# A change to a kernel

A Trainium2 kernel in Tile for eight cores. Each change is traced through the code before it is run; then its result is given, and at the end why.

## The inputs

From the reference program:

~~~python
D_MODEL = 2048
BATCH = 1
SEQ = 512
DEPTH = 1
MEM_LEN = 256
ROPE_THETA = 500000.0
EPS = 1e-6
Q_BLOCK = 128
NEG = -1e30
NSA_HEADS = 16
NSA_KV_HEADS = 4
NSA_HPG = NSA_HEADS // NSA_KV_HEADS
NSA_DK = 96
NSA_DV = 64
NSA_ROT = NSA_DK // 4
CMP_BLOCK = 32
CMP_STRIDE = 16
SEL_BLOCK = 64
SEL_TOPK = 16
WINDOW = 512
MLA_HEADS = 16
MLA_NOPE = 64
MLA_ROPE = 32
MLA_DV = 64
MLA_Q_RANK = 512
MLA_KV_RANK = 256
XA_HEADS = 4
XA_DIM = 128
D_FF = 4 * D_MODEL
SPLITS = (NSA_HEADS * NSA_DK,
          NSA_KV_HEADS * NSA_DK, NSA_KV_HEADS * NSA_DV,
          NSA_KV_HEADS * NSA_DK, NSA_KV_HEADS * NSA_DV,
          NSA_KV_HEADS * NSA_DK, NSA_KV_HEADS * NSA_DV,
          NSA_HEADS * 3,
          MLA_Q_RANK, MLA_KV_RANK, MLA_ROPE,
          D_MODEL, D_MODEL)
D_IN = (NSA_HEADS * NSA_DK + 3 * NSA_KV_HEADS * (NSA_DK + NSA_DV) + NSA_HEADS * 3
        + MLA_Q_RANK + MLA_KV_RANK + MLA_ROPE + 2 * D_MODEL)
kernel_name = 'hybrid_nsa_mla_gated_block'
~~~

The reference program's inputs, by name, type and shape, before any split over the cores:

~~~text
x: bfloat16 [1, 512, 2048]
mem: bfloat16 [1, 256, 2048]
g_mix: bfloat16 [1, 2048]
w_in: bfloat16 [1, 2048, 8400]
cmp_pos_k: bfloat16 [1, 32, 96]
cmp_w1_k: bfloat16 [1, 3072, 96]
cmp_w2_k: bfloat16 [1, 96, 96]
cmp_pos_v: bfloat16 [1, 32, 64]
cmp_w1_v: bfloat16 [1, 2048, 64]
cmp_w2_v: bfloat16 [1, 64, 64]
mla_g_q: bfloat16 [1, 512]
mla_w_uq: bfloat16 [1, 512, 1536]
mla_g_kv: bfloat16 [1, 256]
mla_w_uk: bfloat16 [1, 256, 1024]
mla_w_uv: bfloat16 [1, 256, 1024]
w_o_nsa: bfloat16 [1, 1024, 2048]
w_o_mla: bfloat16 [1, 1024, 2048]
w_out: bfloat16 [1, 2048, 2048]
g_xattn: bfloat16 [1, 2048]
g_mem: bfloat16 [1, 2048]
xa_wq: bfloat16 [1, 2048, 512]
xa_wkv: bfloat16 [1, 2048, 1024]
xa_wo: bfloat16 [1, 512, 2048]
g_mlp: bfloat16 [1, 2048]
w_ff1: bfloat16 [1, 2048, 8192]
w_ff2: bfloat16 [1, 8192, 2048]
g_final: bfloat16 [2048]
~~~

## The kernel

This version passes the check below. Parts that the changes do not touch are left out, as marked.

~~~python
import numpy as np
import ml_dtypes
import concourse.bass as bass
from concourse import mybir
BF = mybir.dt.bfloat16
HF = mybir.dt.float16
F32 = mybir.dt.float32
AF = mybir.ActivationFunctionType
ALU = mybir.AluOpType
AX = mybir.AxisListType
C8 = ("core_a", "core_b", "hbm")
EPS = 1e-6
NEG = -1e30
D = 2048
def input_shard_spec():
    return {
# ... lines 17 to 19 left out
        "xa_wq": (None, C8, None),
        "xa_wo": (None, None, C8),
# ... lines 22 to 25 left out
        "w_ff2": (None, C8, None),
# ... lines 27 to 29 left out
def _tables():
    p = np.arange(128)
    bf = []
    ident = np.eye(128, dtype=np.float32)
# ... lines 34 to 36 left out
    for tt in range(4):
# ... lines 38 to 46 left out
    bf = np.concatenate([ident, mask, cmask.reshape(128, 124), w, sel8, ones], 1)
    def rope(dim):
# ... lines 49 to 51 left out
        cc = np.concatenate([c, c], 1).reshape(4, 128, dim).transpose(1, 0, 2)
        ss = np.concatenate([-s, s], 1).reshape(4, 128, dim).transpose(1, 0, 2)
        return cc.reshape(128, -1), ss.reshape(128, -1)
# ... lines 55 to 60 left out
def kernel(tc, ins, outs):
    nc = tc.nc
    V, S, T, SY = nc.vector, nc.scalar, nc.tensor, nc.sync
    out = outs[0]
    pid = nc.partition_id()
    grp = pid // 2
    bft, ft = _tables()
    bfd = nc.inline_tensor(bft, name="ctab_bf")
    fd = nc.inline_tensor(ft, name="ctab_f")
    from contextlib import ExitStack
# ... lines 71 to 86 stand in the diff
            n = 1
            for d in shape:
                n *= d
            e = 2 if dt == F32 else 1
            v = t[0:p, off // 2:off // 2 + n * e]
            if dt != HF:
                v = v.bitcast(dt)
            if len(shape) > 1:
                names = [f"a{i}" for i in range(len(shape))]
                v = v.rearrange("p (" + " ".join(names) + ") -> p " + " ".join(names), **dict(zip(names, shape)))
            return v
        o_all = [P_.tile([128, 8, 2, 256], HF, name=f"oall{h}") for h in range(2)]
        mx_all = [P_.tile([128, 8, 2, 256], HF, name=f"mxall{h}") for h in range(2)]
        h2_all = [P_.tile([128, 8, 516], BF, name=f"h2all{h}") for h in range(2)]
        rs_rcv = [P_.tile([128, 2, 256], BF, name=f"rsrcv{h}") for h in range(2)]
        of = [t[:].rearrange("p a b c -> p (a b c)") for t in o_all]
        mf = [t[:].rearrange("p a b c -> p (a b c)") for t in mx_all]
        hf = [t[:].rearrange("p a b -> p (a b)") for t in h2_all]
        kv_all = [f[:, 0:3840].bitcast(HF).rearrange("p (t r c) -> p t r c", t=2, r=8) for f in hf]
        cg_all = [f[:, 0:3392].bitcast(F32).rearrange("p (t r c) -> p t r c", t=2, r=8) for f in mf]
        q_rcv = [f[:, 0:2064].bitcast(F32).rearrange("p (r c) -> p r c", r=8) for f in of]
        ox_all = [f[:, 2064:3088].rearrange("p (r c) -> p r c", r=8) for f in of]
        oxs = [f[:, 3604:3732] for f in of]
# ... lines 110 to 120 stand in the diff
        xh = sub(R1, 0, [16, 512])
        wg = sub(R1, 16 * KB, [16, 512], BF)
        memT = sub(R1, 0, [16, 256])
# ... lines 124 to 132 stand in the diff
            for d in shape:
                n *= d
# ... lines 135 to 144 stand in the diff
        u = r2([768], F32)
# ... lines 146 to 152 stand in the diff
        mask = cb[:, 128:256]
        cmask = cb[:, 256:380].rearrange("p (t n) -> p t n", t=4)
        wsel = cb[:, 380:620]
        sel8 = cb[0:8, 620:748]
        ones1 = cb[:, 748:749]
# ... lines 158 to 160 left out
        sbt = cf[:, 320:448].rearrange("p (t c) -> p t c", t=4)
        valid = cf[:, 448:449]
        gsum = cf[:, 449:577]
        identh = P_.tile([128, 128], HF, name="identh")
        sg = P_.tile([128, 4, 512], HF, name="sg")
# ... lines 166 to 181 stand in the diff
        gfin = P_.tile([8, 256], BF, name="gfin")
        r2s = P_.tile([128, 4], F32, name="r2s")
        gT = P_.tile([128, 48], F32, name="gT")
        rp = P_.tile([128, 4], F32, name="rp")
        E1s = ExitStack()
        E1 = E1s.enter_context(tc.sbuf_pool(name="early", bufs=1))
        E2 = E1s.enter_context(tc.sbuf_pool(name="early2", bufs=2))
        x = ins["x"][0]
# ... lines 190 to 195 stand in the diff
        w_uk = E1.tile([128, 2, 128], BF, name="w_uk")
        w_uv = E1.tile([128, 2, 128], BF, name="w_uv")
        w2k = E1.tile([96, 96], BF, name="w2k")
        w2v = E1.tile([64, 64], BF, name="w2v")
        pk = E1.tile([32, 96], BF, name="pk")
        pv = E1.tile([32, 64], BF, name="pv")
        xo = E1.tile([128, 4, 256], BF, name="xo")
        ld = SY.dma_start
        def load_x(tt):
            ld(out=xt[tt], in_=x[tt * 128:(tt + 1) * 128, :])
# ... lines 206 to 208 left out
        ld(out=cb[:], in_=bfd[:])
        ld(out=g42[0:16, :], in_=rows(ins["g_mix"][0]))
        load_x(1)
        ld(out=a1a[:, :, 0:240], in_=wcols(pid * 240 + 1536, 240))
        ld(out=a1a[:, :, 240:346], in_=wcols(pid * 106 + 3456, 106))
        load_x(2)
        load_x(3)
        ld(out=g42[16:32, :], in_=rows(ins["g_mem"][0]))
        ld(out=g42[32:34, :], in_=rows(ins["g_xattn"][0]))
        ld(out=g42[34:36, :], in_=rows(ins["g_mlp"][0]))
        ld(out=a1q, in_=wcols(pid * 192, 192))
        ld(out=cf[:], in_=fd[:])
        ld(out=gB[:, 0:512], in_=ins["mla_g_q"][:, :].to_broadcast([128, 512]))
        ld(out=gB[:, 512:768], in_=ins["mla_g_kv"][:, :].to_broadcast([128, 256]))
        ld(out=w_uq[:], in_=ins["mla_w_uq"][0].rearrange("(k p) c -> p k c", p=128))
        ld(out=w_uk[:], in_=ins["mla_w_uk"][0].rearrange("(k p) c -> p k c", p=128))
        ld(out=w_uv[:], in_=ins["mla_w_uv"][0].rearrange("(k p) c -> p k c", p=128))
        ld(out=pk[:], in_=ins["cmp_pos_k"][0])
        ld(out=pv[:], in_=ins["cmp_pos_v"][0])
        ld(out=w2k[:], in_=ins["cmp_w2_k"][0])
        ld(out=w2v[:], in_=ins["cmp_w2_v"][0])
# ... lines 230 to 241 stand in the diff
            cc.wait_inc(s, 16, acquire=[acq])
        V.tensor_copy(identh[:], ident)
        onesf = E1.tile([128, 128], F32, name="onesf")
        V.memset(onesf[:], 1.0)
        rb = E1.tile([128, 512], F32, name="rb")
        tp = tps(BF)
        T.transpose(tp[:, 0:16], g42[0:16, :], ident[0:16, 0:16])
        V.tensor_copy(gT[:, 0:16], tp[:, 0:16])
# ... lines 250 to 263 left out
        def rms_rows(t, n, junk):
            ss = SM.tile([128, 1], F32, tag="ss", name="ss")
            S.activation(junk, t.bitcast(BF), AF.Square, accum_out=ss[:])
            r = SM.tile([128, 1], F32, tag="rs", name="rs")
            V.tensor_scalar(r[:], ss[:], n * EPS, None, ALU.add)
            rsqrt(r[:], 1)
            return r
# ... lines 271 to 278 stand in the diff
                V.tensor_tensor(dst[:, b * 8:b * 8 + nv, col0:col0 + 128], tv[:, 0:nv, :],
                                gT[:, gcol + b * 8:gcol + b * 8 + nv].unsqueeze(2).to_broadcast([128, nv, 128]), ALU.mult)
                for k in range(nv, 8):
                    S.activation(dst[:, b * 8 + k, col0:col0 + 128], tv[:, k, :], AF.Identity,
                                 scale=gT[:, gcol + b * 8 + k:gcol + b * 8 + k + 1])
        def rope(x3, c3, s3, half, shape):
            ta = E2.tile(shape, F32, tag="ropea", name="ropea")
            tb = E2.tile(shape, F32, tag="ropeb", name="ropeb")
            V.tensor_tensor(ta[:], x3, c3, ALU.mult)
            V.tensor_tensor(tb[:, :, :, 0:half], x3[:, :, :, half:2 * half], s3[:, :, :, 0:half], ALU.mult)
            V.tensor_tensor(tb[:, :, :, half:2 * half], x3[:, :, :, 0:half], s3[:, :, :, half:2 * half], ALU.mult)
# ... lines 290 to 296 stand in the diff
            p2 = SM.tile([128, 1], F32, tag="p2", name="p2")
            V.tensor_scalar(p2[:].bitcast(I32), r[:].bitcast(I32), 23, 23, ALU.arith_shift_right, ALU.arith_shift_left)
            V.tensor_scalar(xt[tt], xt[tt], p2[:], None, ALU.mult)
            ip = SM.tile([128, 1], F32, tag="ip2", name="ip2")
            V.tensor_scalar(ip[:].bitcast(I32), p2[:].bitcast(I32), -1.0, float(0x7F000000), ALU.mult, ALU.add)
            V.tensor_scalar(rp[:, tt:tt + 1], r[:], ip[:], None, ALU.mult)
        def x_stage(h):
# ... lines 304 to 306 left out
            for b in range(4):
                tp = tps(BF)
                tv = tp[:].rearrange("p (k t c) -> p k t c", k=4, t=2)
                for t in range(2):
                    for k in range(4):
                        T.transpose(tv[:, k, t, :], xt[2 * h + t][:, (b * 4 + k) * 128:(b * 4 + k + 1) * 128], ident)
                for k in range(4):
                    kk_ = b * 4 + k
                    gk = gT[:, kk_:kk_ + 1]
                    S.activation(xh[:, kk_, hs], tp[:, k * 256:(k + 1) * 256], AF.Identity, scale=gk)
                    V.scalar_tensor_tensor(xl[:, kk_, hs], tp[:, k * 256:(k + 1) * 256], gk, xh[:, kk_, hs], ALU.mult, ALU.subtract)
# ... lines 318 to 324 stand in the diff
                S.activation(cgs[h][:, t, :], ps[:, 240:346], AF.Identity, scale=rp[:, tt:tt + 1])
                V.tensor_scalar(kvs[h][:, t, :], ps[:, 0:240], rp[:, tt:tt + 1], None, ALU.mult)
            send(cg_all[h], cgs[h], cg_all[h], repeat="R p t c -> S p t R c")
# ... lines 328 to 337 stand in the diff
                V.tensor_scalar(qn[:, t], ps[:, 0:192].rearrange("p (h c) -> p h c", h=2), rp[:, tt:tt + 1], SC, ALU.mult, ALU.mult)
# ... lines 339 to 347 stand in the diff
                    T.transpose(tv[:, hh, t, :], qn16[:, t, hh, :], identh[:])
            S.copy(qT[:, :, h * 256:(h + 1) * 256], tp[0:96, 0:512].rearrange("p (h c) -> p h c", h=2))
        kT = E1.tile([96, 2, 512], HF, name="kT")
        vv = E1.tile([128, 4, 3, 64], HF, name="vv")
        vm = E1.tile([128, 4, 128], HF, name="vm")
        kp = E1.tile([96, 2, 512], HF, name="kp")
        vp = E1.tile([64, 2, 512], HF, name="vp")
        gsg = E1.tile([128, 4, 2, 3], F32, name="gsg")
        posT = E1.tile([96, 64], F32, name="posT")
        kccT = E1.tile([96, 31], HF, name="kccT")
        vcc = [E1.tile([16, 64], HF, name=f"vcc{h}") for h in range(2)]
        def mla_prep(h):
# ... lines 360 to 362 left out
            for t in range(2):
                junk = u.bitcast(BF)
                S.activation(junk[:, 0:512], cv[:, t, 48:560], AF.Square, accum_out=ssq[:, 0, t:t + 1])
                S.activation(junk[:, 512:768], cv[:, t, 560:816], AF.Square, accum_out=ssq[:, 1, t:t + 1])
# ... lines 367 to 369 left out
            S.activation(gsg[:, 2 * h:2 * h + 2, :, :].rearrange("p t h c -> p t (h c)"), cv[:, :, bass.ds(pid * 6, 6)], AF.Tanh, scale=0.5)
# ... lines 371 to 374 left out
            V.tensor_tensor(krn[:, 1, :, 64:96], krf[:, :, 0, :], krn[:, 0, :, 64:96], ALU.subtract)
            for t in range(2):
                tt = 2 * h + t
                V.scalar_tensor_tensor(u[:, 0:512], cv[:, t, 48:560], rq[:, 0, t:t + 1], gB[:, 0:512], ALU.mult, ALU.mult)
                V.scalar_tensor_tensor(u[:, 512:768], cv[:, t, 560:816], rq[:, 1, t:t + 1], gB[:, 512:768], ALU.mult, ALU.mult)
# ... lines 380 to 386 stand in the diff
                    T.transpose(tp[0:96, 768:896], krn[:, e, t, :], identh[:])
                    (V.tensor_copy if e else S.copy)(cT[e][:, :, t * 128:(t + 1) * 128], tv)
                    V.tensor_copy(kmT[e][64:96, :, tt * 128:(tt + 1) * 128], tp[64:96, 768:896].unsqueeze(1).to_broadcast([32, 2, 128]))
            hs = slice(h * 256, (h + 1) * 256)
            ps = acc()
# ... lines 392 to 396 left out
            S.copy(kmT[0][0:64, :, hs], pv2)
            V.tensor_tensor(kmT[1][0:64, :, hs], pv2, kmT[0][0:64, :, hs], ALU.subtract)
            for t in range(2):
                tt = 2 * h + t
                ps = acc()
# ... lines 402 to 405 left out
                ps = acc()
                for k in range(2):
                    T.matmul(ps[:, 0:128], cT[0][:, 4 + k, t * 128:(t + 1) * 128], w_uv[:, k, :], start=(k == 0), stop=(k == 1))
                S.copy(vm[:, tt, :], ps[:, 0:128])
            rope(qmf[:, :, :, 64:96], cbt[:, 2 * h:2 * h + 2, :].unsqueeze(2).to_broadcast([128, 2, 2, 32]),
# ... lines 411 to 417 stand in the diff
                    for hh in range(2):
                        T.transpose(tv[:, e, hh, t, :], qmn[:, e, t, hh, :], identh[:])
            S.copy(qmT[0][:, :, hs], tp[0:96, 0:512].rearrange("p (h c) -> p h c", h=2))
            V.tensor_copy(qmT[1][:, :, hs], tp[0:96, 512:1024].rearrange("p (h c) -> p h c", h=2))
        def nsa_prep(h):
            kvv = kv_all[h].rearrange("p t r c -> p t (r c)")
            kk = E2.tile([128, 2, 3, 96], HF, tag="kk", name="kk")
            for t in range(2):
                src = kvv[:, t, :].rearrange("p (k c) -> p k c", k=3)
                V.tensor_copy(kk[:, t, :, :], src[:, :, bass.ds(grp * 96, 96)])
                V.tensor_copy(vv[:, 2 * h + t, :, :], src[:, :, bass.ds(grp * 64 + 384, 64)])
# ... lines 429 to 435 stand in the diff
                    T.transpose(tv[:, kd, t, :], kk[:, t, kd, :], identh[:])
            for t in range(2):
                T.transpose(tp[0:64, 768 + t * 128:896 + t * 128], vv[:, 2 * h + t, 0, :], identh[:])
            S.copy(kT[:, :, hs], tp[0:96, 256:768].rearrange("p (k c) -> p k c", k=2))
            for i in range(2):
                V.tensor_tensor(kp[:, i, hs].rearrange("p (n j) -> p n j", j=16), tp[0:96, 0:256].rearrange("p (n j) -> p n j", j=16),
                                posT[:, i * 16:(i + 1) * 16].unsqueeze(1).to_broadcast([96, 16, 16]), ALU.add)
                V.tensor_tensor(vp[:, i, hs].rearrange("p (n j) -> p n j", j=16), tp[0:64, 768:1024].rearrange("p (n j) -> p n j", j=16),
                                posT[0:64, 32 + i * 16:32 + (i + 1) * 16].unsqueeze(1).to_broadcast([64, 16, 16]), ALU.add)
# ... lines 445 to 447 left out
        def attn(tt, hh, kind):
            nk = tt + 1
            qs_ = slice(tt * 128, (tt + 1) * 128)
            if kind == 2:
                terms = [(qmT[0][:, hh, qs_], kmT[0][:, hh, :]), (qmT[1][:, hh, qs_], kmT[0][:, hh, :]), (qmT[0][:, hh, qs_], kmT[1][:, hh, :])]
            else:
                terms = [(qT[:, hh, qs_], kT[:, kind, :])]
            s = psS.tile([128, 512], F32, tag="s", name="s")
# ... lines 456 to 458 left out
            T.matmul(s[:, tt * 128:nk * 128], ident, mask, start=False, stop=True)
            nm = SM.tile([128, 1], F32, tag="nm", name="nm")
            V.tensor_reduce(nm[:], s[:, 0:nk * 128], AX.X, ALU.max, negate=True)
            p = E2.tile([128, 512], HF, tag="p", name="p")
            j = kind + 1 if kind < 2 else 3
            S.activation(p[:, 0:nk * 128], s[:, 0:nk * 128], AF.Exp, bias=nm[:], accum_out=sums[tt][:, j, hh:hh + 1])
            tp = tps()
            for k in range(nk):
                T.transpose(tp[:, k * 128:(k + 1) * 128], p[:, k * 128:(k + 1) * 128], identh[:])
            pt = E2.tile([128, 512], HF, tag="pt", name="pt")
            ptc[0] += 1
            (V.tensor_copy if ptc[0] % 2 else S.copy)(pt[:, 0:nk * 128], tp[:, 0:nk * 128])
# ... lines 471 to 474 left out
        def compress(h):
            n0, nb = (0, 15) if h == 0 else (15, 16)
            for (pt, w1, n, outp) in ((kp, w1k, 96, "k"), (vp, w1v, 64, "v")):
                ps = acc()
# ... lines 479 to 484 left out
                g = E2.tile([96, 16], HF, tag="gg", name="gg")
# ... lines 486 to 490 left out
                S.activation(u_, u_, AF.Tanh, scale=0.7978845608028654)
                V.scalar_tensor_tensor(g_, u_, 1.0, xs_, ALU.add, ALU.mult)
                ps2 = acc()
# ... lines 494 to 499 left out
        def cmp_attn(tt, hh):
            nb = 15 if tt < 2 else 31
            s = psS.tile([128, 512], F32, tag="s", name="s")
            T.matmul(s[:, 0:nb], qT[:, hh, tt * 128:(tt + 1) * 128], kccT[:, 0:nb], start=True, stop=False)
            T.matmul(s[:, 0:nb], ident, cmask[:, tt, 0:nb], start=False, stop=True)
            nm = SM.tile([128, 1], F32, tag="nm", name="nm")
            V.tensor_reduce(nm[:], s[:, 0:nb], AX.X, ALU.max, negate=True)
            p = E2.tile([128, 32], HF, tag="pc", name="pc")
            S.activation(p[:, 0:nb], s[:, 0:nb], AF.Exp, bias=nm[:], accum_out=sums[tt][:, 0, hh:hh + 1])
            tp = tps()
            T.transpose(tp[0:15, 0:128], p[:, 0:15], identh[:])
            pt = E2.tile([16, 256], HF, tag="ptc", name="ptc")
# ... lines 512 to 519 left out
        def start_tt(tt):
            sums[tt] = P_.tile([128, 4, 2], F32, name=f"sums{tt}")
            ops_[tt] = psO.tile([128, 4, 2, 64], F32, tag="o", name="o")
        def combine(tt):
            rs = SM.tile([128, 4, 2], F32, tag="rsum", name="rsum")
            V.reciprocal(rs[:], sums[tt][:])
            for hh in range(2):
                g = gsg[:, tt, hh, :]
                gt = SM.tile([128, 3], F32, tag="gt", name="gt")
                V.tensor_scalar(gt[:], g, 0.5, 0.5, ALU.mult, ALU.add)
# ... lines 530 to 536 stand in the diff
            V.tensor_tensor(on[:, 0, :], tmp[:, 0, :], tmp[:, 2, :], ALU.add)
            V.tensor_copy(on[:, 1, :], tmp[:, 3, :])
            tp = tps()
            for i in range(2):
                T.transpose(tp[:, i * 128:(i + 1) * 128], on[:, i, :], identh[:])
            h, t = tt // 2, tt % 2
            S.copy(oT[h][:, :, t * 128:(t + 1) * 128], tp[:, 0:256].rearrange("p (i c) -> p i c", i=2))
        def attention(tt):
            start_tt(tt)
            for kind in (2, 0, 1):
                for hh in range(2):
                    attn(tt, hh, kind)
            for hh in range(2):
                cmp_attn(tt, hh)
# ... lines 551 to 560 stand in the diff
            for m in range(2):
                ld(out=memt[m].bitcast(BF), in_=ins["mem"][0, m * 128:(m + 1) * 128, :])
            wkvd = ins["xa_wkv"][0]
            ld(out=wkv[:, :, 0:128], in_=wkvd[:, bass.ds(grp * 128, 128)].rearrange("(k p) c -> p k c", p=128))
            ld(out=wkv[:, :, 128:256], in_=wkvd[:, bass.ds(grp * 128 + 512, 128)].rearrange("(k p) c -> p k c", p=128))
            mfl = memT.rearrange("p k c -> p (k c)")
# ... lines 567 to 578 stand in the diff
            for i in range(4):
                ld(out=wf1[:, i * 4:(i + 1) * 4, :], in_=ins["w_ff1"][0][i * 512:(i + 1) * 512, :].rearrange("(k p) c -> p k c", p=128))
        def proj(h):
            hs = slice(h * 256, (h + 1) * 256)
            for m in range(2):
                ps = acc()
# ... lines 585 to 591 stand in the diff
                V.tensor_tensor(mxs[h][:, m, :], t1, t2, ALU.add)
            send(mx_all[h][:], mxs[h], mx_all[h][:], repeat="R p i c -> S p R i c")
        HH = W2
        def partial_ss(src, dstps):
            sq = HH.tile([128, 2, 256], BF, tag="sqb", name="sq")
            S.activation(sq[:], src, AF.Square)
# ... lines 598 to 605 left out
        def outq(h):
            hs = slice(h * 256, (h + 1) * 256)
            ps = acc()
            for m in range(2):
# ... lines 610 to 617 stand in the diff
            V.tensor_tensor(hg[:, 1], hgf[:], hg[:, 0], ALU.subtract)
            pss = acc()
            partial_ss(hT[:, :, hs], pss)
            V.tensor_copy(qs[h][:, :, 128].rearrange("p (d q) -> p d q", q=2), pss[:, 0:2].unsqueeze(1).to_broadcast([128, 4, 2]))
            for i in range(2):
                ps = acc()
                for j in range(2):
                    hd = 2 * i + j
                    for m in range(2):
                        for e in range(2):
                            T.matmul(ps[:, j * 256:(j + 1) * 256], w_xq[:, m, hd * 128:(hd + 1) * 128], hg[:, e, m, :], start=(m + e == 0), stop=(m + e == 2))
                (V.tensor_copy if i else S.copy)(qs[h][:, 4 * i:4 * i + 4, 0:128], ps[:].rearrange("p (s c) -> p s c", s=4))
            send(q_rcv[h], qs[h], q_rcv[h], rearrange="R p S c -> S p R c")
        def xattn(h):
            qf = SM.tile([128, 129], F32, tag="qf", name="qf")
            V.tensor_reduce(qf[:], q_rcv[h].rearrange("p r c -> p c r"), AX.X, ALU.add)
            ss = qf[:, 128:129]
            qx = SM.tile([128, 2, 128], BF, tag="qx", name="qx")
# ... lines 636 to 642 stand in the diff
            V.tensor_scalar(rx[:], ss, 1.0 / D, EPS, ALU.mult, ALU.add)
            rsqrt(rx[:], 1)
            nm = SM.tile([128, 1], F32, tag="nm", name="nm")
            V.tensor_reduce(nm[:], s[:, 0:256], AX.X, ALU.max, negate=True)
            V.tensor_tensor(nm[:], nm[:], rx[:], ALU.mult)
            p = W2.tile([128, 256], HF, tag="sqb", name="px")
            sm = SM.tile([128, 1], F32, tag="smx", name="smx")
# ... lines 650 to 661 stand in the diff
            send(ox_all[h], oxs[h], ox_all[h], repeat="R p c -> S p R c")
        def xout(h):
            hs = slice(h * 256, (h + 1) * 256)
            ps = acc()
            for m in range(2):
                for k in range(4):
                    T.matmul(ps[:, m * 256:(m + 1) * 256], w_xo[:, k, m * 128:(m + 1) * 128],
                             ox_all[h][:, 2 * k:2 * k + 2, :].rearrange("p q c -> p (q c)"), start=(k == 0), stop=(k == 3))
            V.tensor_tensor(hT[:, :, hs], ps[:].rearrange("p (m c) -> p m c", m=2), hT[:, :, hs], ALU.add)
            for m in range(2):
                V.tensor_scalar(h2s[h][:, m * 256:(m + 1) * 256], hT[:, m, hs], gT[:, 34 + m:35 + m], None, ALU.mult)
            pss = acc()
            partial_ss(hT[:, :, hs], pss)
            V.tensor_copy(h2s[h][:, 512:516].rearrange("p (t o) -> p t o", t=2), split_hl(pss))
# ... lines 676 to 682 stand in the diff
            S.copy(rss[:], tp[:, 0:512].rearrange("p (t c) -> p t c", t=2))
            send(rs_rcv[h][:], rss[:], rs_rcv[h][:], rearrange="R (S a) t c -> S (R a) t c", sizes={"a": 16})
        with nc.named_scope("x_stage0"):
            x_stage(0)
        with nc.named_scope("a1_stage0"):
            a1_stage(0)
        with nc.named_scope("x_stage1"):
# ... lines 690 to 722 stand in the diff
            attention(0)
        with nc.named_scope("attention1"):
            attention(1)
        send(o_all[0][:], oT[0][:], o_all[0][:], repeat="R p i c -> S p R i c")
        with nc.named_scope("nsa_prep1"):
            nsa_prep(1)
        with nc.named_scope("mla_prep1"):
# ... lines 730 to 742 stand in the diff
            memory()
        with nc.named_scope("outq0"):
            outq(0)
        with nc.named_scope("attention2"):
# ... lines 747 to 765 stand in the diff
            ssr = SM.tile([128, 2], F32, tag="ssr", name="ssr")
            V.tensor_reduce(ssr[:], h2_all[h][:, :, 512:516].rearrange("p r (t o) -> p t r o", t=2), AX.XY, ALU.add)
# ... lines 768 to 774 stand in the diff
                S.activation(rl[:], ps[:, 0:256], AF.Relu)
                V.tensor_tensor(y[:, f, hs], rl[:], rl[:], ALU.mult)
# ... lines 777 to 792 stand in the diff
            xattn(1)
        with nc.named_scope("xout1"):
            xout(1)
        with nc.named_scope("ff10"):
# ... lines 797 to 807 left out
        for tt in range(4):
            h, t = tt // 2, tt % 2
            ps = acc()
            T.matmul(ps[:, 0:256], ident, rs_rcv[h][:, t, :], start=True, stop=False)
            for c in range(8):
                T.matmul(ps[:, 0:256], wsel[:, 112 - 16 * c:240 - 16 * c], ff_rcv[tt][:, c * 256:(c + 1) * 256], start=False, stop=(c == 7))
            junk = L.tile([128, 256], BF, tag="junkf", name="junkf")
            ss = SM.tile([128, 1], F32, tag="ssf", name="ssf")
            S.activation(junk[:], ps[:, 0:256], AF.Square, accum_out=ss[:])
            ps2 = acc()
            T.matmul(ps2[:, 0:1], gsum, ss[:], start=True, stop=True)
# ... lines 819 to 827 left out
~~~

## The check

Each version is built for the chip and then run in the instruction-level simulator with its race detector on. The run must end, and the outputs must be finite and agree with the reference within bounds. A version can fail by a data race, a semaphore race, a deadlock, NaN or inf, wrong values, a read of memory that it has not written, or a refusal by the build. The simulator fills memory that was never written with NaN and refuses most reads of bytes that still belong to an earlier tile. Tile gives a tile its slot at its first write; tiles of one tag take their slots in the order in which the code first writes them, while other ready work may be reordered; a deadlock over slots is found when the kernel is built. The race detector takes semaphore waits and drains, with what follows from them, as order. Queue order serves between TensorE's matmuls and transposes, except in the row-tile case below; on another engine it does not order a compute instruction's write after an earlier compute instruction's read, whatever the distance. It also counts as data races, when nothing orders them, two engines on one PSUM bank and 32-partition quadrant, reads included; two matmuls from different row tiles of one tiling mode into one bank and quadrant; and two Pool instructions in which different Q7 cores both read or both write the same 16 partitions, the cores being counted from each operand's start partition. A wait on an engine's compute instruction covers its earlier compute instructions. Most reads of SBUF or PSUM bytes last written under another tensor's name are refused, padding included.

## Change 1, to the kernel above

~~~diff
--- before.py
+++ after.py
@@ -71,16 +71,24 @@
     st = ExitStack()
     with st:
         P_ = st.enter_context(tc.sbuf_pool(name="persist", bufs=1))
+        W1 = st.enter_context(tc.sbuf_pool(name="work1", bufs=1))
         W2 = st.enter_context(tc.sbuf_pool(name="work2", bufs=2))
         SM = st.enter_context(tc.sbuf_pool(name="small", bufs=4))
         psA = st.enter_context(tc.psum_pool(name="psA", bufs=2))
         psS = st.enter_context(tc.psum_pool(name="psS", bufs=2))
         psT = st.enter_context(tc.psum_pool(name="psT", bufs=2))
-        psO = st.enter_context(tc.psum_pool(name="psO", bufs=2))
+        psO = st.enter_context(tc.psum_pool(name="psO", bufs=1))
+        psF = st.enter_context(tc.psum_pool(name="psF", bufs=1))
         I32 = mybir.dt.int32
         SC = 96.0 ** -0.5
         def acc():
             return psA.tile([128, 512], F32, tag="acc", name="acc")
+        def accS():
+            return psS.tile([128, 512], F32, tag="s", name="s")
+        def fil():
+            return psF.tile([128, 512], F32, tag="f", name="f")
+        def as16(t, dt=HF):
+            return t[:].bitcast(dt)
         def tps(dt=HF):
             return psT.tile([128, 1024], dt, tag="tp", name="tp")
         def sub(t, off, shape, dt=HF, p=128):
@@ -110,11 +118,15 @@
         qs = [hf[1][:, h * 2064:(h + 1) * 2064].bitcast(F32).rearrange("p (r c) -> p r c", r=8) for h in range(2)]
         ff_rcv = [of[t // 2][:, (t % 2) * 2048:(t % 2 + 1) * 2048].bitcast(BF) for t in range(4)]
         fin = [mf[t // 2][:, (t % 2) * 2048:(t % 2 + 1) * 2048].bitcast(BF).rearrange("p (r f) -> p r f", r=8) for t in range(4)]
+        KB = 1024
         R0 = P_.tile([128, 8192], HF, name="R0")
         R1 = P_.tile([128, 16384], HF, name="R1")
-        R2 = P_.tile([128, 17408], HF, name="R2")
-        KB = 1024
-        xt = [sub(R0, t * 4 * KB, [2048], BF) for t in range(4)]
+        R2 = P_.tile([128, 8192], HF, name="R2")
+        R3 = P_.tile([128, 8608], HF, name="R3")
+        hT = P_.tile([128, 2, 512], F32, name="hT")
+        hTf = hT[:].rearrange("p a b -> p (a b)").bitcast(BF)
+        xt = [hTf, of[0][:, 0:2048].bitcast(BF), of[1][:, 0:2048].bitcast(BF), of[1][:, 2048:4096].bitcast(BF)]
+        xl = sub(R0, 0, [16, 512])
         w_on = sub(R0, 0, [8, 256], BF)
         w_om = sub(R0, 4 * KB, [8, 256], BF)
         w_out = sub(R0, 8 * KB, [16, 256], BF)
@@ -124,9 +136,13 @@
         wkv = sub(R1, 8 * KB, [16, 256], BF)
         memt = [sub(R1, (16 + 4 * m) * KB, [2048]) for m in range(2)]
         wf1 = sub(R1, 0, [16, 1024], BF)
-        a1a = sub(R2, 0, [16, 346], BF)
-        a1q = sub(R2, 11072, [16, 192], BF)
-        xl = sub(R2, 17216, [16, 512])
+        a1a = sub(R3, 0, [16, 346], BF)
+        a1q = sub(R3, 11072, [16, 192], BF)
+        w1k = sub(R3, 0, [32, 96], BF, 96)
+        w1v = sub(R3, 6 * KB, [32, 64], BF, 64)
+        w_xq = sub(R3, 10 * KB, [2, 512], BF)
+        w_xo = sub(R3, 12 * KB, [4, 256], BF)
+        xT = sub(R3, 14 * KB, [2, 512], BF)
         o = [0]
         def r2(shape, dt=HF, p=128):
             n = (4 if dt == F32 else 2)
@@ -135,10 +151,6 @@
             off = o[0]
             o[0] += (n + 31) // 32 * 32
             return sub(R2, off, shape, dt, p)
-        w1k = r2([32, 96], BF, 96)
-        w1v = r2([32, 64], BF, 64)
-        qmT = [r2([2, 512], HF, 96) for e in range(2)]
-        kmT = [r2([2, 512], HF, 96) for e in range(2)]
         cT = [r2([6, 256]) for e in range(2)]
         krf = r2([2, 1, 32], F32)
         krn = r2([2, 2, 96])
@@ -146,7 +158,7 @@
         cn = r2([2, 768])
         qmf = r2([2, 2, 96], F32)
         qmn = r2([2, 2, 2, 96])
-        wf2 = sub(R2, 0, [8, 2048], BF)
+        wf2a = sub(R2, 0, [4, 2048], BF)
         cb = P_.tile([128, bft.shape[1]], BF, name="cb")
         cf = P_.tile([128, ft.shape[1]], F32, name="cf")
         ident = cb[:, 0:128]
@@ -166,16 +178,14 @@
         sgt = sg[:].rearrange("p a b -> p (a b)")
         kvs = [sub(sgt, h * 960, [2, 240]) for h in range(2)]
         cgs = [sub(sgt, 1920 + h * 848, [2, 106], F32) for h in range(2)]
-        hT = P_.tile([128, 2, 512], F32, name="hT")
-        xjunk = hT[:].rearrange("p a b -> p (a b)").bitcast(BF)
+        qk = P_.tile([96, 4096], HF, name="qk")
+        qmT = [sub(qk, e * 2 * KB, [2, 512], HF, 96) for e in range(2)]
+        kmT = [sub(qk, (4 + e * 2) * KB, [2, 512], HF, 96) for e in range(2)]
         mxs_ = [P_.tile([128, 516], HF, name=f"mxs{h}") for h in range(2)]
         mxs = [t[:, 0:512].rearrange("p (a b) -> p a b", a=2) for t in mxs_]
         h2s = [t[:].bitcast(BF) for t in mxs_]
         oT = [P_.tile([128, 2, 256], HF, name=f"oT{h}") for h in range(2)]
         rss = P_.tile([128, 2, 256], BF, name="rss")
-        w_xq = P_.tile([128, 2, 512], BF, name="w_xq")
-        w_xo = P_.tile([128, 4, 256], BF, name="w_xo")
-        xT = P_.tile([128, 2, 512], BF, name="xT")
         kx = P_.tile([128, 256], HF, name="kx")
         vx = P_.tile([128, 2, 128], HF, name="vx")
         gF = P_.tile([128, 256], F32, name="gF")
@@ -190,6 +200,9 @@
         win = ins["w_in"][0]
         def wcols(off, n):
             return win[:, bass.ds(off, n)].rearrange("(k p) c -> p k c", p=128)
+        all_recv = [t[:] for t in o_all + mx_all + h2_all + rs_rcv]
+        cc = st.enter_context(tc.collective(replica_groups=[list(range(8))], shared_outs=all_recv, sems=30))
+        sems = list(cc.sems)
         g42 = E1.tile([48, 128], BF, name="g42")
         gB = E1.tile([128, 768], BF, name="gB")
         w_uq = E1.tile([128, 4, 192], BF, name="w_uq")
@@ -230,12 +243,7 @@
         ld(out=wg[:, :, 0:256], in_=wcols(pid * 256 + 4304, 256))
         ld(out=wg[:, :, 256:512], in_=wcols(pid * 256 + 6352, 256))
         ld(out=xo[:], in_=x[:, bass.ds(pid * 256, 256)].rearrange("(t p) c -> p t c", p=128))
-        ld(out=w_xq[:], in_=ins["xa_wq"][0].rearrange("(k p) c -> p k c", p=128))
-        ld(out=w_xo[:], in_=ins["xa_wo"][0].rearrange("(k p) c -> p k c", p=128))
         ld(out=gfin[:], in_=ins["g_final"].rearrange("(c f) -> c f", c=8))
-        all_recv = [t[:] for t in o_all + mx_all + h2_all + rs_rcv]
-        cc = st.enter_context(tc.collective(replica_groups=[list(range(8))], shared_outs=all_recv, sems=30))
-        sems = list(cc.sems)
         def send(dst, src, acq, **kw):
             s = sems.pop(0)
             cc.remote_dma_broadcast_einops(dst, src, remote_sem=s, **kw)
@@ -271,8 +279,8 @@
         def norm_T(xtile, r, dst, gcol, col0):
             V.tensor_scalar(xtile, xtile.bitcast(BF), r[:], float(D) ** 0.5, ALU.mult, ALU.mult)
             for b in range(2):
-                tp = tps()
-                tv = tp[:].rearrange("p (k c) -> p k c", k=8)
+                tp = as16(fil())
+                tv = tp.rearrange("p (k c) -> p k c", k=8)
                 for k in range(8):
                     T.transpose(tv[:, k, :], xtile[:, (b * 8 + k) * 128:(b * 8 + k + 1) * 128], identh[:])
                 nv = 8 if b == 0 else 4
@@ -290,7 +298,7 @@
             V.tensor_tensor(x3, ta[:], tb[:], ALU.add)
         def x_rows(tt):
             ss = SM.tile([128, 1], F32, tag="ss", name="ss")
-            S.activation(xjunk, xt[tt], AF.Square, accum_out=ss[:])
+            S.activation(of[0][:, 2048:4096].bitcast(BF), xt[tt], AF.Square, accum_out=ss[:])
             r = SM.tile([128, 1], F32, tag="rs", name="rs")
             V.tensor_scalar(r[:], ss[:], 1.0 / D, EPS, ALU.mult, ALU.add)
             rsqrt(r[:], 1)
@@ -318,7 +326,7 @@
         def a1_stage(h):
             for t in range(2):
                 tt = 2 * h + t
-                ps = acc()
+                ps = accS()
                 for e, xx in enumerate((xh, xl)):
                     for k in range(16):
                         T.matmul(ps[:, 0:346], xx[:, k, tt * 128:(tt + 1) * 128], a1a[:, k, :], start=(k + e == 0), stop=(k + e == 16))
@@ -328,10 +336,10 @@
             send(kv_all[h], kvs[h], kv_all[h], repeat="R p t c -> S p t R c")
         qT = E1.tile([96, 2, 512], HF, name="qT")
         def q_stage(h):
-            qn = W2.tile([128, 2, 2, 96], F32, tag="hg", name="qn")
+            qn = W1.tile([128, 2, 2, 96], F32, tag="hg", name="qn")
             for t in range(2):
                 tt = 2 * h + t
-                ps = acc()
+                ps = fil()
                 for e, xx in enumerate((xh, xl)):
                     for k in range(16):
                         T.matmul(ps[:, 0:192], xx[:, k, tt * 128:(tt + 1) * 128], a1q[:, k, :], start=(k + e == 0), stop=(k + e == 16))
@@ -339,9 +347,9 @@
             rope(qn[:, :, :, 0:24],
                  ca[:, 2 * h:2 * h + 2, :].unsqueeze(2).to_broadcast([128, 2, 2, 24]),
                  sa[:, 2 * h:2 * h + 2, :].unsqueeze(2).to_broadcast([128, 2, 2, 24]), 12, [128, 2, 2, 24])
-            tp = tps()
+            tp = as16(fil())
             tv = tp[0:96, 0:512].rearrange("p (h t c) -> p h t c", h=2, t=2)
-            qn16 = W2.tile([128, 2, 2, 96], HF, tag="sqb", name="qn16")
+            qn16 = W1.tile([128, 2, 2, 96], HF, tag="qn16", name="qn16")
             S.copy(qn16[:], qn[:])
             for t in range(2):
                 for hh in range(2):
@@ -380,7 +388,7 @@
                 S.copy(cn[:, 0, :], u[:])
                 V.tensor_tensor(cn[:, 1, :], u[:], cn[:, 0, :], ALU.subtract)
                 for e in range(2):
-                    tp = tps()
+                    tp = as16(acc())
                     tv = tp[:, 0:768].rearrange("p (k c) -> p k c", k=6)
                     for k in range(6):
                         T.transpose(tv[:, k, :], cn[:, e, k * 128:(k + 1) * 128], identh[:])
@@ -411,7 +419,7 @@
                  sbt[:, 2 * h:2 * h + 2, :].unsqueeze(2).to_broadcast([128, 2, 2, 32]), 16, [128, 2, 2, 32])
             S.copy(qmn[:, 0], qmf[:])
             V.tensor_tensor(qmn[:, 1], qmf[:], qmn[:, 0], ALU.subtract)
-            tp = tps()
+            tp = as16(acc())
             tv = tp[0:96, :].rearrange("p (e h t c) -> p e h t c", e=2, h=2, t=2)
             for e in range(2):
                 for t in range(2):
@@ -429,7 +437,7 @@
             rope(kk[:, :, :, 0:24], ca[:, 2 * h:2 * h + 2, :].unsqueeze(2).to_broadcast([128, 2, 3, 24]),
                  sa[:, 2 * h:2 * h + 2, :].unsqueeze(2).to_broadcast([128, 2, 3, 24]), 12, [128, 2, 3, 24])
             hs = slice(h * 256, (h + 1) * 256)
-            tp = tps()
+            tp = as16(acc())
             tv = tp[0:96, 0:768].rearrange("p (k t c) -> p k t c", k=3, t=2)
             for kd in (1, 2, 0):
                 for t in range(2):
@@ -530,7 +538,7 @@
                 V.tensor_tensor(rs[:, 0:3, hh], rs[:, 0:3, hh], gt[:], ALU.mult)
             if tt == 0:
                 V.tensor_scalar(rs[:, 0, :], rs[:, 0, :], valid, None, ALU.mult)
-            tmp = W2.tile([128, 4, 128], F32, tag="t1", name="otmp")
+            tmp = W1.tile([128, 4, 128], F32, tag="otmp", name="otmp")
             V.tensor_tensor(tmp[:].rearrange("p k (h c) -> p k h c", h=2), ops_[tt][:], rs[:].unsqueeze(3).to_broadcast([128, 4, 2, 64]), ALU.mult)
             on = E2.tile([128, 2, 128], HF, tag="on", name="on")
             V.tensor_tensor(tmp[:, 0, :], tmp[:, 0, :], tmp[:, 1, :], ALU.add)
@@ -551,10 +559,10 @@
             combine(tt)
         def gates():
             for m in range(4):
-                ps = acc()
+                ps = fil()
                 for k in range(16):
                     T.matmul(ps[:], wg[:, k, m * 128:(m + 1) * 128], xh[:, k, :], start=(k == 0), stop=(k == 15))
-                gz = W2.tile([128, 512], F32, tag="t1", name="gz")
+                gz = W1.tile([128, 512], F32, tag="gz", name="gz")
                 V.tensor_tensor(gz[:], ps[:], rb[:], ALU.mult)
                 S.activation(sg[:, m, :], gz[:], AF.Tanh, scale=0.5)
         def memory():
@@ -567,12 +575,12 @@
             rm = [rms_rows(memt[m], D, mfl[:, m * 2048:(m + 1) * 2048]) for m in range(2)]
             for m in range(2):
                 norm_T(memt[m], rm[m], memT, 16, m * 128)
-            ps = acc()
+            ps = fil()
             for k in range(16):
                 T.matmul(ps[:, 0:256], wkv[:, k, 0:128], memT[:, k, :], start=(k == 0), stop=(k == 15))
             V.tensor_copy(kx[:], ps[:, 0:256])
             for m in range(2):
-                ps = acc()
+                ps = fil()
                 for k in range(16):
                     T.matmul(ps[:, 0:128], memT[:, k, m * 128:(m + 1) * 128], wkv[:, k, 128:256], start=(k == 0), stop=(k == 15))
                 V.tensor_copy(vx[:, m, :], ps[:, 0:128])
@@ -585,7 +593,7 @@
                 for ab, w in ((0, w_on), (1, w_om)):
                     for r in range(8):
                         T.matmul(ps[:, ab * 256:(ab + 1) * 256], w[:, r, m * 128:(m + 1) * 128], o_all[h][:, r, ab, :], start=(r == 0), stop=(r == 7))
-                tt_ = W2.tile([128, 512], F32, tag="t1", name="t1")
+                tt_ = W1.tile([128, 512], F32, tag="t1", name="t1")
                 t1, t2 = tt_[:, 0:256], tt_[:, 256:512]
                 V.scalar_tensor_tensor(t1, sg[:, m, hs], 1.0, ps[:, 0:256], ALU.add, ALU.mult)
                 V.scalar_tensor_tensor(t2, sg[:, 2 + m, hs], 1.0, ps[:, 256:512], ALU.add, ALU.mult)
@@ -610,8 +618,8 @@
                 for k in range(16):
                     T.matmul(ps[:, m * 256:(m + 1) * 256], w_out[:, k, m * 128:(m + 1) * 128], mx_all[h][:, k // 2, k % 2, :], start=(k == 0), stop=(k == 15))
             V.scalar_tensor_tensor(hT[:, :, hs], ps[:].rearrange("p (m c) -> p m c", m=2), 0.5, xT[:, :, hs], ALU.mult, ALU.add)
-            hgf = W2.tile([128, 2, 256], F32, tag="t1", name="hgf")
-            hg = W2.tile([128, 2, 2, 256], BF, tag="hg", name="hg")
+            hgf = W1.tile([128, 2, 256], F32, tag="t1", name="hgf")
+            hg = W1.tile([128, 2, 2, 256], BF, tag="hg", name="hg")
             for m in range(2):
                 V.tensor_scalar(hgf[:, m, :], hT[:, m, hs], gT[:, 32 + m:33 + m], None, ALU.mult)
             S.copy(hg[:, 0], hgf[:])
@@ -636,7 +644,7 @@
             V.tensor_scalar(qf[:, 0:128], qf[:, 0:128], 128.0 ** -0.5, None, ALU.mult)
             V.tensor_copy(qx[:, 0, :], qf[:, 0:128])
             V.tensor_tensor(qx[:, 1, :], qf[:, 0:128], qx[:, 0, :], ALU.subtract)
-            s = psS.tile([128, 512], F32, tag="s", name="s")
+            s = fil()
             for e in range(2):
                 T.matmul(s[:, 0:256], qx[:, e, :], kx[:], start=(e == 0), stop=(e == 1))
             rx = SM.tile([128, 1], F32, tag="rx", name="rx")
@@ -650,12 +658,12 @@
             S.activation(p[:], s[:, 0:256], AF.Exp, bias=nm[:], scale=rx[:], accum_out=sm[:])
             V.reciprocal(sm[:], sm[:])
             V.tensor_scalar(p[:], p[:], sm[:], None, ALU.mult)
-            tp = tps()
+            tp = as16(fil())
             for m in range(2):
                 T.transpose(tp[:, m * 128:(m + 1) * 128], p[:, m * 128:(m + 1) * 128], identh[:])
             pt = W2.tile([128, 256], HF, tag="sqb", name="ptx")
             V.tensor_copy(pt[:], tp[:, 0:256])
-            ps = acc()
+            ps = fil()
             for m in range(2):
                 T.matmul(ps[:, 0:128], vx[:, m, :], pt[:, m * 128:(m + 1) * 128], start=(m == 0), stop=(m == 1))
             S.copy(oxs[h], ps[:, 0:128])
@@ -676,7 +684,7 @@
             send(h2_all[h][:], h2s[h], h2_all[h][:], repeat="R p c -> S p R c")
             hb = W2.tile([128, 2, 256], BF, tag="sqb", name="hb")
             S.copy(hb[:], hT[:, :, hs])
-            tp = tps(BF)
+            tp = as16(acc(), BF)
             for t in range(2):
                 for m in range(2):
                     T.transpose(tp[:, t * 256 + m * 128:t * 256 + (m + 1) * 128], hb[:, m, t * 128:(t + 1) * 128], ident)
@@ -690,33 +698,28 @@
             x_stage(1)
         with nc.named_scope("a1_stage1"):
             a1_stage(1)
-        for tt in range(4):
-            dg = W2.tile([128, 128], F32, tag="t1", name="diag")
-            V.tensor_scalar(dg[:], ident, rp[:, tt:tt + 1], None, ALU.mult)
-            ps = acc()
-            T.matmul(ps[:, 0:128], onesf[:], dg[:], start=True, stop=True)
-            S.copy(rb[:, tt * 128:(tt + 1) * 128], ps[:, 0:128])
+        with nc.named_scope("nsa_prep0"):
+            nsa_prep(0)
+        with nc.named_scope("mla_prep0"):
+            mla_prep(0)
         with nc.named_scope("q_stage0"):
             q_stage(0)
         with nc.named_scope("q_stage1"):
             q_stage(1)
-        tp = tps(BF)
+        tp = as16(fil(), BF)
         T.transpose(tp[0:96, 0:32], pk[:], ident[0:32, 0:32])
         T.transpose(tp[0:64, 32:64], pv[:], ident[0:32, 0:32])
+        T.transpose(tp[:, 64:100], g42[0:36, :], ident[0:36, 0:36])
         V.tensor_copy(posT[:, 0:32], tp[0:96, 0:32])
         V.tensor_copy(posT[0:64, 32:64], tp[0:64, 32:64])
-        tp = tps(BF)
-        T.transpose(tp[:, 0:36], g42[0:36, :], ident[0:36, 0:36])
-        V.tensor_copy(gT[:, 16:36], tp[:, 16:36])
+        V.tensor_copy(gT[:, 16:36], tp[:, 80:100])
         ld(out=w1k, in_=ins["cmp_w1_k"][0].rearrange("(j d) c -> d j c", d=96))
         ld(out=w1v, in_=ins["cmp_w1_v"][0].rearrange("(j d) c -> d j c", d=64))
         ld(out=w_on, in_=ins["w_o_nsa"][0].rearrange("(k p) c -> p k c", p=128))
         ld(out=w_om, in_=ins["w_o_mla"][0].rearrange("(k p) c -> p k c", p=128))
         ld(out=w_out, in_=ins["w_out"][0].rearrange("(k p) c -> p k c", p=128))
-        with nc.named_scope("nsa_prep0"):
-            nsa_prep(0)
-        with nc.named_scope("mla_prep0"):
-            mla_prep(0)
+        ld(out=w_xq, in_=ins["xa_wq"][0].rearrange("(k p) c -> p k c", p=128))
+        ld(out=w_xo, in_=ins["xa_wo"][0].rearrange("(k p) c -> p k c", p=128))
         with nc.named_scope("compress0"):
             compress(0)
         with nc.named_scope("attention0"):
@@ -730,13 +733,19 @@
             mla_prep(1)
         with nc.named_scope("compress1"):
             compress(1)
-        with nc.named_scope("gates"):
-            gates()
-        tp = tps(BF)
+        tp = as16(fil(), BF)
         for m in range(2):
             for t in range(4):
                 T.transpose(tp[:, m * 512 + t * 128:m * 512 + (t + 1) * 128], xo[:, t, m * 128:(m + 1) * 128], ident)
-        V.tensor_copy(xT[:], tp[:].rearrange("p (m c) -> p m c", m=2))
+        V.tensor_copy(xT, tp.rearrange("p (m c) -> p m c", m=2))
+        for tt in range(4):
+            dg = W1.tile([128, 128], F32, tag="gz", name="diag")
+            V.tensor_scalar(dg[:], ident, rp[:, tt:tt + 1], None, ALU.mult)
+            ps = fil()
+            T.matmul(ps[:, 0:128], onesf[:], dg[:], start=True, stop=True)
+            S.copy(rb[:, tt * 128:(tt + 1) * 128], ps[:, 0:128])
+        with nc.named_scope("gates"):
+            gates()
         with nc.named_scope("proj0"):
             proj(0)
         with nc.named_scope("memory"):
@@ -747,19 +756,25 @@
             attention(2)
         with nc.named_scope("xattn0"):
             xattn(0)
+        with nc.named_scope("xout0"):
+            xout(0)
         with nc.named_scope("attention3"):
             attention(3)
         send(o_all[1][:], oT[1][:], o_all[1][:], repeat="R p i c -> S p R i c")
-        for i in range(4):
-            ld(out=wf2[:, i * 2:(i + 1) * 2, :], in_=ins["w_ff2"][0][i * 256:(i + 1) * 256, :].rearrange("(k p) c -> p k c", p=128))
+        with nc.named_scope("proj1"):
+            proj(1)
         E1s.close()
         L = st.enter_context(tc.sbuf_pool(name="late", bufs=1))
         L2 = st.enter_context(tc.sbuf_pool(name="late2", bufs=2))
-        ps = acc()
+        wf2b = L.tile([128, 4, 2048], BF, name="wf2b")
+        w2d = ins["w_ff2"][0]
+        for i in range(2):
+            ld(out=wf2a[:, i * 2:(i + 1) * 2, :], in_=w2d[i * 256:(i + 1) * 256, :].rearrange("(k p) c -> p k c", p=128))
+        for i in range(2):
+            ld(out=wf2b[:, i * 2:(i + 1) * 2, :], in_=w2d[512 + i * 256:768 + i * 256, :].rearrange("(k p) c -> p k c", p=128))
+        ps = fil()
         T.matmul(ps[:, 0:256], sel8, gfin[:], start=True, stop=True)
         V.tensor_copy(gF[:], ps[:, 0:256])
-        with nc.named_scope("xout0"):
-            xout(0)
         y = L.tile([128, 8, 512], BF, name="y")
         def ff1(h):
             hs = slice(h * 256, (h + 1) * 256)
@@ -768,7 +783,7 @@
             V.tensor_scalar(ssr[:], ssr[:], 1.0 / D, EPS, ALU.mult, ALU.add)
             V.reciprocal(r2s[:, 2 * h:2 * h + 2], ssr[:])
             for f in range(8):
-                ps = acc()
+                ps = accS()
                 for k in range(16):
                     T.matmul(ps[:, 0:256], wf1[:, k, f * 128:(f + 1) * 128], h2_all[h][:, k // 2, (k % 2) * 256:(k % 2 + 1) * 256], start=(k == 0), stop=(k == 15))
                 rl = L2.tile([128, 256], BF, tag="rl", name="rl")
@@ -777,16 +792,14 @@
         def ff2(tt):
             fs = L2.tile([128, D], BF, tag="fs", name="fs")
             for c in range(4):
-                ps = psS.tile([128, 512], F32, tag="s", name="s") if c % 2 else acc()
+                ps = tps()[:].bitcast(F32)
                 for f in range(8):
-                    T.matmul(ps[:], y[:, f, tt * 128:(tt + 1) * 128], wf2[:, f, c * 512:(c + 1) * 512], start=(f == 0), stop=(f == 7))
+                    T.matmul(ps, y[:, f, tt * 128:(tt + 1) * 128], (wf2a if f < 4 else wf2b)[:, f % 4, c * 512:(c + 1) * 512], start=(f == 0), stop=(f == 7))
                 if c % 2:
-                    V.tensor_scalar(fs[:, c * 512:(c + 1) * 512], ps[:], r2s[:, tt:tt + 1], None, ALU.mult)
+                    V.tensor_scalar(fs[:, c * 512:(c + 1) * 512], ps, r2s[:, tt:tt + 1], None, ALU.mult)
                 else:
-                    S.activation(fs[:, c * 512:(c + 1) * 512], ps[:], AF.Identity, scale=r2s[:, tt:tt + 1])
+                    S.activation(fs[:, c * 512:(c + 1) * 512], ps, AF.Identity, scale=r2s[:, tt:tt + 1])
             send(ff_rcv[tt], fs[:], ff_rcv[tt], rearrange="R (S a) c -> S (R a) c", sizes={"a": 16})
-        with nc.named_scope("proj1"):
-            proj(1)
         with nc.named_scope("outq1"):
             outq(1)
         with nc.named_scope("xattn1"):
~~~

### Trace

1. The hunks, in order.
- Pools: W1 (bufs=1) is added, psO goes from 2 to 1, psF (1) is added, with the helpers `accS`, `fil` and `as16`.
- R2 shrinks to 8192 halves and R3 (8608) is added. `xt` moves into hT and o_all, and `xl` into R0.
- `a1a`, `a1q`, `w1k`, `w1v`, `w_xq`, `w_xo` and `xT` go into R3. `qmT` and `kmT` go into the new `qk`. `wf2` splits into `wf2a` (R2) and `wf2b` (late pool).
- The collective is entered before the loads.
- Many PSUM tiles change tag: `norm_T`, `q_stage`, `gates`, `memory` and `xattn` use "f"; `a1_stage` and `ff1` use "s"; the preps and `xout` use "acc"; `ff2` uses "tp".
- The junk of `x_rows` moves to `of[0]`.
- Work tiles move from W2 to W1.
- `nsa_prep(0)` and `mla_prep(0)` move ahead of `q_stage(0)`. The `rb` loop moves after `mla_prep(1)`. The posT and gT transposes share one tile.
- `xout(0)` and `proj(1)` move earlier.

2. PSUM count: 2+2+2+1+1 = 8 banks of 2 KiB. The Trainium skill gives 8 banks per partition, so it fits. `o` is 4·2·64·4 = 2048 B, which is one bank.

3. Region sizes.
- R2: cT 2·3072, krf 256, krn 768, u 3072, cn 3072, qmf 1536, qmn 1536. The sum is 16384 B, exactly 8192 halves. `wf2a` is 4·2048·2 = 16384 B.
- R3: `a1a` takes 0..11072 and `a1q` takes 11072..17216, which is 8608 halves. Later come `w1k` 0..6144, `w1v` to 10240, `w_xq` to 12288, `w_xo` to 14336 and `xT` to 16384.
- `qk`: four views of 2 KiB fill 8192 B.
- R0: `xl` takes 16 KiB, and so do `w_on`, `w_om` and `w_out` together.

No view runs out of its tile.

4. Could the new users of R0 and R3 overwrite live operands? The loads of `w1k`, `w_on`, `w_xq` and the rest are written after `q_stage(1)`, the last reader of `xl` and `a1q`. They are views of the same tiles, so the overlap is tracked. `gates` reads `xh` (R1), and `memory` still follows it. Closed.

5. Slots of psF, with one buffer. In `xattn`, `s = fil()` is last read by the Exp, before `tp = as16(fil())` is written. `tp` is last read by the copy into `pt`, before `ps = fil()` is written. In `q_stage`, each `ps` is drained by `V.tensor_scalar(qn[:, t], ...)` before the next one. W1 tag "hg": `qn` is finished by `S.copy(qn16[:], qn[:])` and `qT`, long before `hg`. Tag "gz": four diag tiles, then the gate tiles, each consumed in turn. No tile outlives the first write of the next one, so there is no cycle.

6. `xt[1..3]` lie in buffers that peers write. `of[1]` holds `xt[2]` and `xt[3]`. A peer sends `o_all[1]` after `attention(3)`, which needs the h=1 data that every core sends in `a1_stage(1)`, and that follows the transposes of `xt[2]` and `xt[3]`. For `of[0]`, `xt[1]` is ordered the same way by `a1_stage(0)`. The junk of `x_rows(2)` and `x_rows(3)` is written into `of[0][:, 2048:4096]` after the send of `a1_stage(0)`. A peer's `o_all[0]` needs only h=0 data by value. Between them `send` places `cc.wait_inc(s, 16, acquire=[acq])` for the h=1 transfers, but the printed lines do not say on which queue that wait stands. A possible race, left open.

7. The moved preps: which inputs must exist? `nsa_prep(0)` now follows `a1_stage(1)` directly. It reads `kv_all[0]`, acquired in `send`; `ca` and `sa` from `cf`, loaded; and `identh`, written early. It also reads posT:
`V.tensor_tensor(kp[:, i, hs]..., tp[0:96, 0:256]..., posT[:, i * 16:(i + 1) * 16].unsqueeze(1).to_broadcast([96, 16, 16]), ALU.add)`
and `posT[0:64, 32 + i * 16:32 + (i + 1) * 16]` for `vp`.

8. Who writes posT? It is created by `posT = E1.tile([96, 64], F32, name="posT")`, after the definition of `q_stage`. The printed writes are `V.tensor_copy(posT[:, 0:32], tp[0:96, 0:32])` and `V.tensor_copy(posT[0:64, 32:64], tp[0:64, 32:64])`. In the old file they stand before `nsa_prep(0)`. In the new one they stand after `q_stage(1)`, hence after `nsa_prep(0)`.

Could a left-out line write it earlier? Lines 250 to 263 precede its creation. The prologue from `x_stage(0)` to `nsa_prep(0)` is printed as calls: `x_stage`, `a1_stage`, `x_stage`, `a1_stage`. None of these needs posT in its printed lines, and a second initialisation would make the printed copies pointless.

Trip i=0 for h=0 reads posT columns 0..15 with no earlier write, and i=1 reads 16..31 likewise. The order is kept as written: the later copies become writes after a read, so no scheduling can put them first. posT does not even have a slot at that read, because a slot comes at the first write.

9. Other inputs of the moved code. `mla_prep(0)` reads `gB`, `w_uq`, `w_uk` and `w_uv`, loaded early, and `cg_all`. These are written before. `rb` is read only in `gates`, after its moved loop. `gT[:, 16:36]` from `tp[:, 80:100]`: the transpose goes to 64..99, so 64+16 = 80, correct. Its readers (`norm_T` with column 16, `outq`, `xout`) all come later.

10. Space, printed tiles only, padded to 32 B.
- Persistent, sums included: 162688 B. W1: 2048+768+2048+2048+2048 = 8960. W2: 2048. SM: 4·(11·32+544+512) = 5632. Together 179328.
- Late: `wf2b` 16384, `y` 8192, `junkf` 512, and two each of `rl` 512 and `fs` 4096, which is 34304.

The total is 213632 B. The Trainium skill puts the usable space at about 208 KiB (212992 B) after the descriptor scratch. The excess is 640 B against a figure given as approximate, so a refusal for space is possible but not established.

11. `ff2`: `ps = tps()[:].bitcast(F32)` is [128, 512] fp32 in one bank, and f runs 0..3 on `wf2a` and 4..7 on `wf2b[:, f % 4]`. `wf2b` takes rows 512..1023 of the weight, matching f = 4..7. Closed.

12. Ranking. The read of posT in `nsa_prep(0)` before any write is present on every schedule and independent of the limits. The space total is over only an approximate limit, and the junk in `of[0]` is only a possible race. The forecast is a refused read of memory that was never written, at the first `kp` addition of `nsa_prep(0)`.

Verdict before the run: it reads memory that it has not written, or goes out of bounds (chance of passing: 4 in 100).

### Result

The version was refused by the build.

~~~text
ValueError: Not enough space for pool "late2" with 10 kb per partition, max_allocated=0 in MemoryType.SB. There was 7.28125 kb per partition left
Pool allocated at kernel.py:841
~~~

## Trying a fix

Step 10 found the space risk: late2 needs 10240 B and 7456 remain, 2784 short. y, 8192 B, fits in R3 over w1k and w1v, dead after compress(1). Steps 8 and 6 supply two more repairs: posT before nsa_prep(0), and private R2 junk instead of of[0].

~~~diff
--- before.py
+++ after.py
@@ -299,5 +299,5 @@
         def x_rows(tt):
             ss = SM.tile([128, 1], F32, tag="ss", name="ss")
-            S.activation(of[0][:, 2048:4096].bitcast(BF), xt[tt], AF.Square, accum_out=ss[:])
+            S.activation(wf2a[:, 0, :], xt[tt], AF.Square, accum_out=ss[:])
             r = SM.tile([128, 1], F32, tag="rs", name="rs")
             V.tensor_scalar(r[:], ss[:], 1.0 / D, EPS, ALU.mult, ALU.add)
@@ -699,4 +699,11 @@
         with nc.named_scope("a1_stage1"):
             a1_stage(1)
+        tp = as16(fil(), BF)
+        T.transpose(tp[0:96, 0:32], pk[:], ident[0:32, 0:32])
+        T.transpose(tp[0:64, 32:64], pv[:], ident[0:32, 0:32])
+        T.transpose(tp[:, 64:100], g42[0:36, :], ident[0:36, 0:36])
+        V.tensor_copy(posT[:, 0:32], tp[0:96, 0:32])
+        V.tensor_copy(posT[0:64, 32:64], tp[0:64, 32:64])
+        V.tensor_copy(gT[:, 16:36], tp[:, 80:100])
         with nc.named_scope("nsa_prep0"):
             nsa_prep(0)
@@ -707,11 +714,4 @@
         with nc.named_scope("q_stage1"):
             q_stage(1)
-        tp = as16(fil(), BF)
-        T.transpose(tp[0:96, 0:32], pk[:], ident[0:32, 0:32])
-        T.transpose(tp[0:64, 32:64], pv[:], ident[0:32, 0:32])
-        T.transpose(tp[:, 64:100], g42[0:36, :], ident[0:36, 0:36])
-        V.tensor_copy(posT[:, 0:32], tp[0:96, 0:32])
-        V.tensor_copy(posT[0:64, 32:64], tp[0:64, 32:64])
-        V.tensor_copy(gT[:, 16:36], tp[:, 80:100])
         ld(out=w1k, in_=ins["cmp_w1_k"][0].rearrange("(j d) c -> d j c", d=96))
         ld(out=w1v, in_=ins["cmp_w1_v"][0].rearrange("(j d) c -> d j c", d=64))
@@ -776,5 +776,5 @@
         T.matmul(ps[:, 0:256], sel8, gfin[:], start=True, stop=True)
         V.tensor_copy(gF[:], ps[:, 0:256])
-        y = L.tile([128, 8, 512], BF, name="y")
+        y = sub(R3, 0, [8, 512], BF)
         def ff1(h):
             hs = slice(h * 256, (h + 1) * 256)
~~~

Without y in the late pool, 15648 B remain for late2, which takes 10240. The bytes of y end below w_xq at 10 KiB, and the overlap with the old weights is tracked. posT is written before its first reader, and the junk precedes every other use of R2. The main risk is a hidden race between cores or a left-out use that the new order disturbs; the space itself is settled by the arithmetic. Chance of passing: 66 in 100.

The patched version passed the check.

The pass confirms that the pools now fit and that the patched order meets the check; the patched version was not run on a chip. It cures the refusal, since `y` takes bytes already reserved. The figures 10240 and 7456 are the message's; step 10 counted 9216 B for `late2`, from its printed tiles `rl` and `fs`. No run tested the `posT` or junk hunk alone, so step 6's race is not shown. Given up: `mla_prep(0)`'s writes to `cT` in R2 follow the junk. Half of `wf2b` could have moved into R3 instead.

## Why change 1 failed

The deciding rule is in the message: a pool must fit in what remains per partition once the pools still open are counted. The Trainium skill's SBUF page puts the usable space at about 208 KiB. Before the change all of `wf2` lay in R2, so the late pool held `y` without `wf2b`. For `posT` the rule is the check's: its writes must be written before its first reader, as they once were.

On a chip. The build refuses this version, so no program exists and nothing reaches a chip.

The trace in hindsight. Step 10 reached the right place and step 12 ranked it wrongly. The sum stands on recount: 179328 + 34304 = 213632 B, 640 B over 212992. It was set aside as "a refusal for space is possible but not established", because the skill's figure is approximate.

Yet it counted printed tiles only, so it was a lower bound. A lower bound already over the limit should have led, since the build comes before any run.

Steps 7 and 8 describe a separate fault: `nsa_prep(0)` reads `posT` before any printed write. By the code it is real, but the build stopped first, so its outcome was not run. The patched version does not have it.

Step 6 left the junk in `of[0]` open. The patched version moves it into R2, so its run does not decide whether the old place raced. The step's remark about the queue on which `cc.wait_inc` stands is beside the point: by default it executes nothing and holds no engine.

To carry over. When a change moves a large buffer into a late pool, add up the tiles of all the pools that are open together. If the printed tiles alone exceed the usable SBUF, rank the build's refusal above any fault that needs a run.
